# Moving the attention and head transposes from TensorE to DMA transposes of 16-bit planes, with the PSUM banks and the deferred pipeline regrouped

A Trainium2 kernel in Tile, reviewed for correctness before it was run.

## The reference

~~~python
import jax, jax.numpy as jnp
from jax import lax
import numpy as np
D_MODEL = 2048
BATCH = 1
SEQ = 256
DEPTH = 1
N_HEADS_A = D_MODEL // 256
HEAD_DIM_A = 128
WIDTH_A = N_HEADS_A * HEAD_DIM_A
MOBA_BLOCK = 256
MOBA_TOPK = 3
Q_CHUNK = 128
SGU_WIDTH = D_MODEL // 2
SGU_GROUPS = 8
SGU_GROUP_DIM = SGU_WIDTH // SGU_GROUPS
SGU_CHUNK = 128
N_MEM = 256
N_HEADS_M = 4
HEAD_DIM_M = D_MODEL // 8
WIDTH_M = N_HEADS_M * HEAD_DIM_M
D_FF = -(-8 * D_MODEL // (3 * 256)) * 256
N_BRANCH = 3
W_IN_COLS = 3 * WIDTH_A + 2 * SGU_WIDTH + WIDTH_M + N_BRANCH * D_MODEL
SPLITS = [WIDTH_A, 2 * WIDTH_A, 3 * WIDTH_A, 3 * WIDTH_A + SGU_WIDTH,
          3 * WIDTH_A + 2 * SGU_WIDTH, 3 * WIDTH_A + 2 * SGU_WIDTH + WIDTH_M]
NEG_INF = -1e30
EPS = 1e-6
kernel_name = 'hybrid_moba_gmlp_memxattn_block'
def rmsnorm(x, g):
    xf = x.astype(jnp.float32)
    y = xf * lax.rsqrt(jnp.mean(xf * xf, axis=-1, keepdims=True) + EPS)
    return (y * g.astype(jnp.float32)).astype(x.dtype)
def alibi_slopes(n_heads):
    return 2.0 ** (-8.0 * jnp.arange(1, n_heads + 1, dtype=jnp.float32) / n_heads)
def moba_attention(q, k, v):
    B, H, S, dh = q.shape
    nb = -(-S // MOBA_BLOCK)
    pad = nb * MOBA_BLOCK - S
    kb = jnp.pad(k, ((0, 0), (0, 0), (0, pad), (0, 0))).reshape(B, H, nb, MOBA_BLOCK, dh)
    vb = jnp.pad(v, ((0, 0), (0, 0), (0, pad), (0, 0))).reshape(B, H, nb, MOBA_BLOCK, dh)
    slopes = alibi_slopes(H)
    q = q * dh ** -0.5
    kmean = jnp.mean(kb.astype(jnp.float32), axis=3)
    gate = jnp.einsum('bhtd,bhnd->bhtn', q.astype(jnp.float32), kmean)
    q_block = jnp.arange(S) // MOBA_BLOCK
    past = jnp.arange(nb)[None, :] < q_block[:, None]
    gate = jnp.where(past, gate, NEG_INF)
    n_sel = min(MOBA_TOPK, nb)
    _, sel = lax.top_k(gate, n_sel)
    nq = S // Q_CHUNK
    qc = jnp.moveaxis(q.reshape(B, H, nq, Q_CHUNK, dh), 2, 0)
    selc = jnp.moveaxis(sel.reshape(B, H, nq, Q_CHUNK, n_sel), 2, 0)
    bi = jnp.arange(B)[:, None, None, None]
    hi = jnp.arange(H)[None, :, None, None]
    def one_chunk(args):
        qi, si, c = args
        t = c * Q_CHUNK + jnp.arange(Q_CHUNK)
        own = (c * Q_CHUNK) // MOBA_BLOCK
        k_sel = kb[bi, hi, si]
        v_sel = vb[bi, hi, si]
        s_pos = si[..., None] * MOBA_BLOCK + jnp.arange(MOBA_BLOCK)
        sc_sel = jnp.einsum('bhqd,bhqnkd->bhqnk', qi, k_sel).astype(jnp.float32)
        dist_sel = (t[None, None, :, None, None] - s_pos).astype(jnp.float32)
        sc_sel = sc_sel - slopes[None, :, None, None, None] * dist_sel
        valid = jnp.arange(n_sel) < own
        sc_sel = jnp.where(valid[:, None], sc_sel, NEG_INF)
        k_own = lax.dynamic_index_in_dim(kb, own, axis=2, keepdims=False)
        v_own = lax.dynamic_index_in_dim(vb, own, axis=2, keepdims=False)
        o_pos = own * MOBA_BLOCK + jnp.arange(MOBA_BLOCK)
        dist_own = (t[:, None] - o_pos[None, :]).astype(jnp.float32)
        sc_own = jnp.einsum('bhqd,bhkd->bhqk', qi, k_own).astype(jnp.float32)
        sc_own = jnp.where(dist_own >= 0, sc_own - slopes[None, :, None, None] * dist_own, NEG_INF)
        sc = jnp.concatenate([sc_sel.reshape(B, H, Q_CHUNK, n_sel * MOBA_BLOCK), sc_own], axis=-1)
        p = jax.nn.softmax(sc, axis=-1).astype(v.dtype)
        p_sel = p[..., :n_sel * MOBA_BLOCK].reshape(B, H, Q_CHUNK, n_sel, MOBA_BLOCK)
        p_own = p[..., n_sel * MOBA_BLOCK:]
        return (jnp.einsum('bhqnk,bhqnkd->bhqd', p_sel, v_sel)
                + jnp.einsum('bhqk,bhkd->bhqd', p_own, v_own))
    out = lax.map(one_chunk, (qc, selc, jnp.arange(nq)))
    return jnp.moveaxis(out, 0, 2).reshape(B, H, S, dh)
def spatial_gating(u, v, g, w_s, b_s):
    B, S, _ = u.shape
    u = jax.nn.gelu(u)
    v = rmsnorm(jax.nn.gelu(v), g)
    nc = S // SGU_CHUNK
    vc = v.reshape(B, nc, SGU_CHUNK, SGU_GROUPS, SGU_GROUP_DIM)
    w = w_s * jnp.tril(jnp.ones((SGU_CHUNK, SGU_CHUNK), dtype=w_s.dtype))
    mixed = jnp.einsum('gts,bnsgc->bntgc', w, vc) + b_s.T[None, None, :, :, None]
    return u * mixed.reshape(B, S, SGU_WIDTH)
def memory_attention(qm, km, vm):
    sc = jnp.einsum('bshd,bmhd->bhsm', qm, km).astype(jnp.float32) * HEAD_DIM_M ** -0.5
    p = jax.nn.softmax(sc, axis=-1).astype(vm.dtype)
    return jnp.einsum('bhsm,bmhd->bshd', p, vm)
def setup_inputs(seed: int = 0) -> dict:
    key = jax.random.key(seed)
    ks = jax.random.split(key, 20)
    f32 = jnp.float32
    def nrm(k, shape, fan_in):
        return jax.random.normal(k, shape, f32) * fan_in ** -0.5
    def gain(k, shape):
        return 1.0 + 0.01 * jax.random.normal(k, shape, f32)
    return {
        'x': jax.random.normal(ks[0], (BATCH, SEQ, D_MODEL), f32),
        'mem': jax.random.normal(ks[1], (BATCH, N_MEM, D_MODEL), f32),
        'g_mix': gain(ks[2], (DEPTH, D_MODEL)),
        'w_in': nrm(ks[3], (DEPTH, D_MODEL, W_IN_COLS), D_MODEL),
        'gq_a': gain(ks[4], (DEPTH, HEAD_DIM_A)),
        'gk_a': gain(ks[5], (DEPTH, HEAD_DIM_A)),
        'g_sgu': gain(ks[6], (DEPTH, SGU_WIDTH)),
        'w_sgu': nrm(ks[7], (DEPTH, SGU_GROUPS, SGU_CHUNK, SGU_CHUNK), SGU_CHUNK),
        'b_sgu': gain(ks[8], (DEPTH, SGU_GROUPS, SGU_CHUNK)),
        'gq_m': gain(ks[9], (DEPTH, HEAD_DIM_M)),
        'gk_m': gain(ks[10], (DEPTH, HEAD_DIM_M)),
        'g_mem': gain(ks[11], (DEPTH, D_MODEL)),
        'w_mem_kv': nrm(ks[12], (DEPTH, D_MODEL, 2 * WIDTH_M), D_MODEL),
        'w_branch': nrm(ks[13], (DEPTH, N_BRANCH, WIDTH_A, D_MODEL), WIDTH_A),
        'w_out': nrm(ks[14], (DEPTH, D_MODEL, D_MODEL), D_MODEL),
        'g_ffn': gain(ks[15], (DEPTH, D_MODEL)),
        'w_gate_up': nrm(ks[16], (DEPTH, D_MODEL, 2 * D_FF), D_MODEL),
        'w_down': nrm(ks[17], (DEPTH, D_FF, D_MODEL), D_FF),
    }
def reference(x, mem, g_mix, w_in, gq_a, gk_a, g_sgu, w_sgu, b_sgu, gq_m, gk_m, g_mem,
              w_mem_kv, w_branch, w_out, g_ffn, w_gate_up, w_down):
    B, S, _ = x.shape
    M = mem.shape[1]
    for l in range(DEPTH):
        h = rmsnorm(x, g_mix[l])
        z = h @ w_in[l]
        qa, ka, va, ub, vb, qm, gates = jnp.split(z, SPLITS, axis=-1)
        qa = rmsnorm(qa.reshape(B, S, N_HEADS_A, HEAD_DIM_A), gq_a[l]).transpose(0, 2, 1, 3)
        ka = rmsnorm(ka.reshape(B, S, N_HEADS_A, HEAD_DIM_A), gk_a[l]).transpose(0, 2, 1, 3)
        va = va.reshape(B, S, N_HEADS_A, HEAD_DIM_A).transpose(0, 2, 1, 3)
        ya = moba_attention(qa, ka, va).transpose(0, 2, 1, 3).reshape(B, S, WIDTH_A)
        yb = spatial_gating(ub, vb, g_sgu[l], w_sgu[l], b_sgu[l])
        kvm = rmsnorm(mem, g_mem[l]) @ w_mem_kv[l]
        km, vm = jnp.split(kvm, 2, axis=-1)
        km = rmsnorm(km.reshape(B, M, N_HEADS_M, HEAD_DIM_M), gk_m[l])
        vm = vm.reshape(B, M, N_HEADS_M, HEAD_DIM_M)
        qm = rmsnorm(qm.reshape(B, S, N_HEADS_M, HEAD_DIM_M), gq_m[l])
        ym = memory_attention(qm, km, vm).reshape(B, S, WIDTH_M)
        ga, gb, gm = jnp.split(jax.nn.sigmoid(gates), N_BRANCH, axis=-1)
        merged = (ga * (ya @ w_branch[l, 0]) + gb * (yb @ w_branch[l, 1])
                  + gm * (ym @ w_branch[l, 2]))
        x = x + merged @ w_out[l]
        hf = rmsnorm(x, g_ffn[l])
        gt, up = jnp.split(hf @ w_gate_up[l], 2, axis=-1)
        x = x + (jax.nn.silu(gt) * up) @ w_down[l]
    return x
_first_inputs = setup_inputs
def setup_inputs(seed=0):
    import zlib
    import numpy as np
    out = dict(_first_inputs(seed))
    spreads = {}
    factors = {'g_mix': 8.0,
     'gq_a': 8.0,
     'gk_a': 8.0,
     'g_sgu': 8.0,
     'b_sgu': 8.0,
     'gq_m': 8.0,
     'gk_m': 8.0,
     'g_mem': 8.0,
     'g_ffn': 8.0}
    for name, (base, spread) in spreads.items():
        noise = np.random.default_rng([zlib.crc32(name.encode()), seed]).standard_normal(out[name].shape)
        drawn = base * np.exp(spread * noise) if base else spread * noise
        out[name] = __import__('jax').numpy.asarray(drawn.astype(out[name].dtype))
    for name, factor in factors.items():
        out[name] = (out[name] * factor).astype(out[name].dtype)
    return out
_narrow_inputs = setup_inputs
def setup_inputs(seed=0):
    out = dict(_narrow_inputs(seed))
    wider = {'gq_a': 5.14,
     'gk_a': 4.36,
     'g_sgu': 8.7,
     'b_sgu': 6.76,
     'gq_m': 4.72,
     'gk_m': 4.47,
     'g_mem': 4.82,
     'g_ffn': 5.66}
    for name, times in wider.items():
        mean = out[name].mean()
        out[name] = (mean + times * (out[name] - mean)).astype(out[name].dtype)
    return out
_drawn_inputs = setup_inputs
def setup_inputs(seed=0):
    import zlib
    import numpy as np
    out = dict(_drawn_inputs(seed))
    spreads = {}
    factors = {}
    for name, (base, spread) in spreads.items():
        noise = np.random.default_rng([zlib.crc32(name.encode()), seed]).standard_normal(out[name].shape)
        drawn = base * np.exp(spread * noise) if base else spread * noise
        out[name] = __import__('jax').numpy.asarray(drawn.astype(out[name].dtype))
    for name, factor in factors.items():
        out[name] = (out[name] * factor).astype(out[name].dtype)
    return out
~~~

## The kernel before

This version passed the check below.

~~~python
import math
from collections import deque
from contextlib import ExitStack
import concourse.bass as bass
import concourse.tile as tile
from concourse import mybir
from concourse._compat import with_exitstack
F32 = mybir.dt.float32
F32R = mybir.dt.float32r
U16 = mybir.dt.uint16
AF = mybir.ActivationFunctionType
ALU = mybir.AluOpType
AX = mybir.AxisListType
P = 128
S = 256
NT = S // P
D = 2048
KD = D // P
NC = 512
HA = 8
HM = 4
WA = 1024
DFF = 5632
NFF = DFF // NC
EPS = 1e-6
COL_Q, COL_K, COL_V, COL_U, COL_VB, COL_QM, COL_G = 0, 1024, 2048, 3072, 4096, 5120, 6144
NK = 2
GAIN_NAMES = ["g_mem", "g_mix", "g_ffn", "gq_a", "gk_a", "gq_m", "gk_m", "b_sgu"]
GAINS = {"mem": 0, "mix": 16, "ffn": 32, "qa": 48, "ka": 49, "qm": 50, "km": 52, "b": 54}
NGAIN = 62
@with_exitstack
def hybrid_block(ctx: ExitStack, tc: tile.TileContext, x, xT, memr, memT_in, gains, g_sgu, w_sguT, w_in, w_mem_kv,
                 w_branch, w_out, w_gate_up, w_down, out):
    nc = tc.nc
    cp = ctx.enter_context(tc.tile_pool(name="cp", bufs=1))
    big = ctx.enter_context(tc.tile_pool(name="big", bufs=14))
    wk = ctx.enter_context(tc.tile_pool(name="wk", bufs=12))
    wr = ctx.enter_context(tc.tile_pool(name="wr", bufs=6))
    wsp = ctx.enter_context(tc.tile_pool(name="wsp", bufs=4))
    st = ctx.enter_context(tc.tile_pool(name="st", bufs=8))
    tr = ctx.enter_context(tc.tile_pool(name="tr", bufs=2))
    ps_acc = ctx.enter_context(tc.tile_pool(name="ps_acc", bufs=4, space=bass.MemoryType.PSUM))
    ps_tp = ctx.enter_context(tc.tile_pool(name="ps_tp", bufs=2, space=bass.MemoryType.PSUM))
    ps_sm = ctx.enter_context(tc.tile_pool(name="ps_sm", bufs=2, space=bass.MemoryType.PSUM))
    def bigt(shape, dtype=F32, nm="big"):
        return big.tile(shape, dtype, tag="big", name=nm)
    def quad(nm):
        return bigt([P, 2, 4, S], F32R, nm)
    def wkt(nm="wk"):
        return wk.tile([P, NC], F32, tag="wk", name=nm)
    def stt(n, nm="st"):
        return st.tile([P, 16], F32, tag="st", name=nm)[:, :n]
    def acct():
        return ps_acc.tile([P, NC], F32, tag="acc", name="acc")
    def tpt():
        return ps_tp.tile([P, NC], F32, tag="tp", name="tp")
    def smt():
        return ps_sm.tile([P, NC], F32, tag="sm", name="sm")
    def rawt():
        return wr.tile([P, NK * NC], F32, tag="raw", name="raw")
    gT = cp.tile([P, NGAIN], F32, name="gT")
    nc.scalar.dma_start(gT, gains)
    ident = cp.tile([P, P], F32, name="ident")
    nc.gpsimd.memset(ident, 0.0)
    nc.gpsimd.affine_select(out=ident, in_=ident, compare_op=ALU.not_equal, fill=1.0, base=0,
                            pattern=[[-1, P]], channel_multiplier=1)
    mhalf = cp.tile([P, 16], F32, name="mhalf")
    nc.vector.memset(mhalf, -0.5)
    warm = cp.tile([P, 16], F32, name="warm")
    nc.scalar.activation(warm, mhalf, AF.Copy)
    for nm, n, s in (("qa", 1, 128.0 ** -0.5), ("qm", 2, 256.0 ** -0.5), ("b", 8, 0.5)):
        o = GAINS[nm]
        nc.vector.tensor_scalar_mul(gT[:, o:o + n], gT[:, o:o + n], s)
    dist = cp.tile([P, 3 * P], F32, name="dist")
    nc.gpsimd.iota(dist[:, 0:P], pattern=[[-1, P]], base=0, channel_multiplier=1,
                   allow_small_or_imprecise_dtypes=True)
    nc.gpsimd.iota(dist[:, P:3 * P], pattern=[[-1, 2 * P]], base=P, channel_multiplier=1,
                   allow_small_or_imprecise_dtypes=True)
    nc.gpsimd.affine_select(out=dist[:, 0:P], in_=dist[:, 0:P], compare_op=ALU.is_ge, fill=1e33, base=0,
                            pattern=[[-1, P]], channel_multiplier=1)
    nc.gpsimd.affine_select(out=dist[:, P:3 * P], in_=dist[:, P:3 * P], compare_op=ALU.is_ge, fill=1e33, base=P,
                            pattern=[[-1, 2 * P]], channel_multiplier=1)
    def gcol(nm, i=0):
        return gT[:, GAINS[nm] + i:GAINS[nm] + i + 1]
    def rpow(dst, src):
        nc.gpsimd.tensor_tensor(out=dst, in0=src, in1=mhalf[:, :src.shape[1]], op=ALU.pow)
    later, clock = deque(), [0]
    def defer(f, units=1):
        later.append((clock[0] + units, f))
    def tick():
        clock[0] += 1
        if later and later[0][0] < clock[0]:
            later.popleft()[1]()
    def flush():
        while later:
            later.popleft()[1]()
    def split_evac(hi, lo, src, scale):
        if isinstance(scale, float):
            nc.scalar.activation(hi, src, AF.Copy, scale=scale)
        else:
            nc.scalar.activation(hi, src, AF.Identity, scale=scale)
        nc.vector.scalar_tensor_tensor(lo, src, scale, hi.bitcast(F32), op0=ALU.mult, op1=ALU.subtract)
    def split_w(raw, hi, lo):
        nc.scalar.activation(hi, raw, AF.Copy)
        nc.vector.tensor_tensor(out=lo, in0=raw, in1=hi.bitcast(F32), op=ALU.subtract)
    def unit_tiles():
        raw = rawt()
        hi = wsp.tile([P, NK, NC], F32R, tag="whi", name="whi")
        lo = wsp.tile([P, NK, NC], F32R, tag="wlo", name="wlo")
        return raw.rearrange("p (k n) -> p k n", k=NK), hi, lo
    def load_w(src):
        raw, hi, lo = unit_tiles()
        nc.sync.dma_start(raw, src.rearrange("p (k n) -> p k n", k=NK))
        split_w(raw, hi, lo)
        return hi, lo
    def product(src, quads, first=None, last=False):
        accs = [acct() for _ in range(NT)]
        nk = 4 * len(quads)
        def mms(k, t, hi, lo):
            q, i = quads[k // 4], k % NK
            a_hi = q[:, 0, k % 4, t * P:(t + 1) * P]
            a_lo = q[:, 1, k % 4, t * P:(t + 1) * P]
            nc.tensor.matmul(accs[t], a_hi, hi[:, i, :], start=(k == 0), stop=False)
            nc.tensor.matmul(accs[t], a_hi, lo[:, i, :], start=False, stop=False)
            nc.tensor.matmul(accs[t], a_lo, hi[:, i, :], start=False, stop=(k == nk - 1))
        if last:
            units = [load_w(src[u]) for u in range(nk // NK)]
            for t in range(NT):
                for k in range(nk):
                    mms(k, t, *units[k // NK])
            return accs
        for u in range(nk // NK):
            hi, lo = first(u, src[u]) if first else load_w(src[u])
            tick()
            for k in range(u * NK, (u + 1) * NK):
                for t in range(NT):
                    mms(k, t, hi, lo)
        return accs
    def to_quad(nm, tiles, c0=0, scale=None, wait=4):
        q = quad(nm)
        turned = tr.tile([P, 2, 4, S], U16, tag="tr", name="turned")
        def turn_planes():
            for t in range(NT):
                planes = wk.tile([P, 2, NC], U16, tag="wk", name="planes")
                words = tiles[t][:, c0:c0 + NC].bitcast(U16).rearrange("p (n h) -> p h n", h=2)
                nc.vector.tensor_copy(planes, words)
                for h in range(2):
                    nc.sync.dma_start_transpose(turned[:, h, :, t * P:(t + 1) * P], planes[:, h, :])
        def join():
            v = tr.tile([P, 4, S], F32, tag="v", name="v", bufs=1)
            nc.scalar.activation(v.bitcast(U16).rearrange("p c (s h) -> p h c s", h=2), turned, AF.Copy)
            if scale is None:
                split_evac(q[:, 0, :, :], q[:, 1, :, :], v, 1.0)
            else:
                for c in range(4):
                    split_evac(q[:, 0, c, :], q[:, 1, c, :], v[:, c, :], scale(c0 // P + c))
        defer(turn_planes)
        defer(join, wait)
        return q
    def quad_in(src, i, q, g):
        raw = rawt().rearrange("p (c s) -> p c s", c=4)
        nc.sync.dma_start(raw, src[:, 4 * i:4 * (i + 1), :])
        for c in range(4):
            split_evac(q[:, 0, c, :], q[:, 1, c, :], raw[:, c, :], gcol(g, 4 * i + c))
    def row_rstd(stats, r):
        mv = stt(2, "mv")
        nc.vector.bn_aggr(mv, stats)
        ms = stt(1, "ms")
        nc.vector.scalar_tensor_tensor(ms, mv[:, 0:1], mv[:, 0:1], mv[:, 1:2], op0=ALU.mult, op1=ALU.add)
        nc.vector.tensor_scalar_add(ms, ms, EPS)
        rpow(r, ms)
    def rows_rstd(src, nm):
        rs = [cp.tile([P, 1], F32, name=f"rstd_{nm}{t}") for t in range(NT)]
        def go(t):
            stats = st.tile([P, D // NC, 6], F32, tag="bn", name="bn", bufs=4)
            for h in range(2):
                raw = rawt()
                nc.sync.dma_start(raw, src[t * P:(t + 1) * P, h * 2 * NC:(h + 1) * 2 * NC])
                for c in range(2):
                    nc.vector.bn_stats(stats[:, 2 * h + c, :], raw[:, c * NC:(c + 1) * NC])
            row_rstd(stats, rs[t])
        for t in range(NT):
            defer(lambda t=t: go(t))
        return rs
    def head_norm(acc, rstd, hd):
        nh = NC // hd
        y = wkt("y")
        nc.scalar.activation(y, acc, AF.Identity, scale=rstd)
        sq = wkt("sq")
        nc.scalar.activation(sq, acc, AF.Square, scale=rstd)
        ss = stt(nh, "ss")
        nc.vector.tensor_reduce(out=ss, in_=sq.rearrange("p (h d) -> p h d", h=nh), axis=AX.X, op=ALU.add)
        nc.vector.tensor_scalar(ss, ss, 1.0 / hd, EPS, op0=ALU.mult, op1=ALU.add)
        r = stt(nh, "r")
        rpow(r, ss)
        y3 = y.rearrange("p (h d) -> p h d", h=nh)
        nc.vector.tensor_tensor(out=y3, in0=y3, in1=r[:, :, None].to_broadcast([P, nh, hd]), op=ALU.mult)
        return y
    def heads_T(dst, y, c0, t, hd, g):
        ps = tpt().rearrange("p (c s) -> p c s", c=4)
        for c in range(4):
            nc.tensor.transpose(ps[:, c, :], y[:, c * P:(c + 1) * P], ident)
        nj = hd // P
        for j in range(nj):
            nc.scalar.activation(dst[:, c0 + j:c0 + 4:nj, t * P:(t + 1) * P], ps[:, j:4:nj, :], AF.Identity,
                                 scale=gcol(g, j))
    def heads(dst, accs, rs, n, hd, g):
        for t in range(NT):
            y = head_norm(accs[t], rs[t], hd)
            defer(lambda y=y, t=t: heads_T(dst, y, 4 * n, t, hd, g), 2)
    memT = [quad("memT") for _ in range(4)]
    def first(u, src):
        if u:
            if u % 2 == 0:
                quad_in(memT_in, u // 2, memT[u // 2], "mem")
            return load_w(src)
        raw, hi, lo = unit_tiles()
        q, mraw = memT[0], rawt().rearrange("p (c s) -> p c s", c=4)
        src = src.rearrange("p (k n) -> p k n", k=NK)
        nc.sync.dma_start(mraw[:, 0, :], memT_in[:, 0, :])
        nc.sync.dma_start(raw[:, 0, :], src[:, 0, :])
        nc.sync.dma_start(raw[:, 1, :], src[:, 1, :])
        nc.sync.dma_start(mraw[:, 1:4, :], memT_in[:, 1:4, :])
        for c in range(4):
            split_evac(q[:, 0, c, :], q[:, 1, c, :], mraw[:, c, :], gcol("mem", c))
            if c < NK:
                split_w(raw[:, c, :], hi[:, c, :], lo[:, c, :])
        return hi, lo
    kmT = bigt([P, 2 * HM, S], F32, "kmT")
    vm = bigt([P, NT, WA], F32, "vm")
    hT = [quad("hT") for _ in range(4)]
    accs = product(w_mem_kv[0], memT, first=first)
    rstd_m = rows_rstd(memr, "m")
    defer(lambda: heads(kmT, accs, rstd_m, 0, 256, "km"))
    accs1 = product(w_mem_kv[1], memT)
    heads(kmT, accs1, rstd_m, 1, 256, "km")
    for i in range(4):
        defer(lambda i=i: quad_in(xT, i, hT[i], "mix"))
    rstd = rows_rstd(x, "x")
    for n in range(2):
        vaccs = product(w_mem_kv[2 + n], memT)
        for t in range(NT):
            nc.scalar.activation(vm[:, t, n * NC:(n + 1) * NC], vaccs[t], AF.Identity, scale=rstd_m[t])
    flush()
    qmT = bigt([P, 2 * HM, S], F32, "qmT")
    for n in range(2):
        accs = product(w_in[COL_QM // NC + n], hT)
        heads(qmT, accs, rstd, n, 256, "qm")
    def softmax_rows(sc, parts):
        n = len(parts)
        mx, sm, rs = stt(n, "mx"), stt(n, "sum"), stt(n, "rs")
        for i, (a, b) in enumerate(parts):
            nc.vector.tensor_reduce(out=mx[:, i:i + 1], in_=sc[:, a:b], axis=AX.X, op=ALU.max, negate=True)
        for i, (a, b) in enumerate(parts):
            nc.scalar.activation(sc[:, a:b], sc[:, a:b], AF.Exp, bias=mx[:, i:i + 1], accum_out=sm[:, i:i + 1])
        nc.vector.reciprocal(rs, sm)
        for i, (a, b) in enumerate(parts):
            nc.vector.tensor_scalar_mul(sc[:, a:b], sc[:, a:b], rs[:, i:i + 1])
    def pipelined(n, stages):
        for step in range(n + len(stages) - 1):
            for i, f in enumerate(stages):
                if 0 <= step - i < n:
                    defer(lambda f=f, j=step - i: f(j))
    yM = [quad("yM") for _ in range(2)]
    sc_m, pT_m = {}, {}
    def mem_scores(h):
        ps = smt()
        for t in range(NT):
            for j in range(2):
                nc.tensor.matmul(ps[:, t * S:(t + 1) * S], qmT[:, 2 * h + j, t * P:(t + 1) * P],
                                 kmT[:, 2 * h + j, :], start=(j == 0), stop=(j == 1))
        sc_m[h] = sc = wkt("sc")
        nc.scalar.activation(sc, ps, AF.Copy)
        softmax_rows(sc, [(0, S), (S, 2 * S)])
    def mem_turn(h):
        sc = sc_m.pop(h)
        pt = tpt().rearrange("p (m s) -> p m s", m=2)
        for m in range(2):
            for t in range(NT):
                nc.tensor.transpose(pt[:, m, t * P:(t + 1) * P], sc[:, t * S + m * P:t * S + (m + 1) * P], ident)
        pT_m[h] = pT = wkt("pT").rearrange("p (m s) -> p m s", m=2)
        nc.vector.tensor_copy(pT, pt)
    def mem_values(h):
        pT = pT_m.pop(h)
        pv = smt().rearrange("p (j s) -> p j s", j=2)
        for j in range(2):
            for m in range(2):
                nc.tensor.matmul(pv[:, j, :], vm[:, m, h * 256 + j * P:h * 256 + (j + 1) * P], pT[:, m, :],
                                 start=(m == 0), stop=(m == 1))
        q, c = yM[h // 2], 2 * (h % 2)
        split_evac(q[:, 0, c:c + 2, :], q[:, 1, c:c + 2, :], pv, 1.0)
    pipelined(HM, (mem_scores, mem_turn, mem_values))
    qT = bigt([P, HA, S], F32, "qT")
    kT = bigt([P, HA, S], F32, "kT")
    va = bigt([P, NT, WA], F32, "va")
    for dst, col, g in ((qT, COL_Q, "qa"), (kT, COL_K, "ka")):
        for n in range(2):
            accs = product(w_in[col // NC + n], hT)
            heads(dst, accs, rstd, n, P, g)
    for n in range(2):
        accs = product(w_in[COL_V // NC + n], hT)
        for t in range(NT):
            nc.scalar.activation(va[:, t, n * NC:(n + 1) * NC], accs[t], AF.Identity, scale=rstd[t])
    yA = [quad("yA") for _ in range(2)]
    sc_a, pT_a = {}, {}
    def scores(h):
        ps = smt()
        nc.tensor.matmul(ps[:, 0:P], qT[:, h, 0:P], kT[:, h, 0:P], start=True, stop=True)
        nc.tensor.matmul(ps[:, P:3 * P], qT[:, h, P:S], kT[:, h, :], start=True, stop=True)
        sc_a[h] = sc = wkt("sc")
        nc.vector.scalar_tensor_tensor(sc[:, :3 * P], dist, -(2.0 ** (-8.0 * (h + 1) / HA)), ps[:, :3 * P],
                                       op0=ALU.mult, op1=ALU.add)
        softmax_rows(sc, [(0, P), (P, 3 * P)])
    def turn(h):
        sc = sc_a.pop(h)
        pt = tpt()
        for b in range(3):
            nc.tensor.transpose(pt[:, b * P:(b + 1) * P], sc[:, b * P:(b + 1) * P], ident)
        pT_a[h] = pT = wkt("pT")
        nc.vector.tensor_copy(pT[:, :3 * P], pt[:, :3 * P])
    def values(h):
        pT = pT_a.pop(h)
        pv = smt()[:, :S]
        nc.tensor.matmul(pv, va[:, 0, h * P:(h + 1) * P], pT[:, 0:S], start=True, stop=False)
        nc.tensor.matmul(pv[:, P:S], va[:, 1, h * P:(h + 1) * P], pT[:, S:S + P], start=False, stop=True)
        q, c = yA[h // 4], h % 4
        split_evac(q[:, 0, c, :], q[:, 1, c, :], pv, 1.0)
    pipelined(HA, (scores, turn, values))
    wsT = bigt([P, 8, P], F32, "wsT")
    nc.sync.dma_start(wsT, w_sguT)
    nc.gpsimd.affine_select(out=wsT, in_=wsT, compare_op=ALU.is_ge, fill=0.0, base=0,
                            pattern=[[0, 8], [1, P]], channel_multiplier=-1)
    g_bc = bigt([P, WA], F32, "g_bc")
    nc.sync.dma_start(g_bc, g_sgu.to_broadcast([P, WA]))
    C0 = math.sqrt(2.0 / math.pi)
    def gelu2(dst, acc, rs):
        y = wkt("y")
        nc.scalar.activation(y, acc, AF.Identity, scale=rs)
        sq = wkt("sq")
        nc.scalar.activation(sq, acc, AF.Square, scale=rs)
        nc.vector.tensor_scalar(sq, sq, 0.044715, 1.0, op0=ALU.mult, op1=ALU.add)
        nc.vector.tensor_tensor(out=sq, in0=sq, in1=y, op=ALU.mult)
        nc.scalar.activation(sq, sq, AF.Tanh, scale=C0)
        nc.vector.scalar_tensor_tensor(dst, sq, 1.0, y, op0=ALU.add, op1=ALU.mult)
    vb = bigt([P, NT, WA], F32, "vb")
    ss_v = [cp.tile([P, 2], F32, name=f"ssv{t}") for t in range(NT)]
    for n in range(2):
        accs = product(w_in[COL_VB // NC + n], hT)
        for t in range(NT):
            v2 = vb[:, t, n * NC:(n + 1) * NC]
            gelu2(v2, accs[t], rstd[t])
            sq = wkt("sq")
            nc.scalar.activation(sq, v2, AF.Square, accum_out=ss_v[t][:, n:n + 1])
    for t in range(NT):
        r = stt(2, "rv")
        nc.vector.tensor_tensor(out=r[:, 0:1], in0=ss_v[t][:, 0:1], in1=ss_v[t][:, 1:2], op=ALU.add)
        nc.vector.tensor_scalar(r[:, 0:1], r[:, 0:1], 0.25 / WA, EPS, op0=ALU.mult, op1=ALU.add)
        rpow(r[:, 1:2], r[:, 0:1])
        nc.vector.tensor_scalar_mul(r[:, 1:2], r[:, 1:2], 0.25)
        nc.vector.scalar_tensor_tensor(vb[:, t, :], vb[:, t, :], r[:, 1:2], g_bc, op0=ALU.mult, op1=ALU.mult)
    ub = bigt([P, NT, WA], F32, "ub")
    yB = [None, None]
    def mix(n, t):
        ps = smt()
        for c in range(4):
            g = 4 * n + c
            nc.tensor.matmul(ps[:, c * P:(c + 1) * P], wsT[:, g, :], vb[:, t, g * P:(g + 1) * P],
                             start=True, stop=True)
        for c in range(4):
            g = 4 * n + c
            u = ub[:, t, g * P:(g + 1) * P]
            nc.vector.scalar_tensor_tensor(u, ps[:, c * P:(c + 1) * P], gcol("b", g), u, op0=ALU.add, op1=ALU.mult)
    for n in range(2):
        accs = product(w_in[COL_U // NC + n], hT)
        for t in range(NT):
            gelu2(ub[:, t, n * NC:(n + 1) * NC], accs[t], rstd[t])
        for t in range(NT):
            defer(lambda n=n, t=t: mix(n, t), 2)
        yB[n] = to_quad("yB", [ub[:, t, :] for t in range(NT)], n * NC)
    mT = []
    for n in range(D // NC):
        gates = []
        for b in range(3):
            accs = product(w_in[(COL_G + b * D) // NC + n], hT)
            gs = []
            for t in range(NT):
                g = wkt("gate")
                nc.scalar.activation(g, accs[t], AF.Sigmoid, scale=rstd[t])
                gs.append(g)
            gates.append(gs)
        if n == 0:
            flush()
        for i, (b, yq) in enumerate(((0, yA), (2, yM), (1, yB))):
            accs = product(w_branch[b, n], yq)
            for t in range(NT):
                nc.vector.tensor_tensor(out=gates[b][t], in0=accs[t], in1=gates[b][t], op=ALU.mult)
                if i:
                    nc.vector.tensor_tensor(out=gates[0][t], in0=gates[0][t], in1=gates[b][t], op=ALU.add)
        mT.append(to_quad("mT", gates[0]))
    xr = [bigt([P, D], F32, f"xr{t}") for t in range(NT)]
    for t in range(NT):
        nc.sync.dma_start(xr[t], x[t * P:(t + 1) * P, :])
    x2T = []
    bn2 = [st.tile([P, D // NC, 6], F32, tag="bn", name="bn", bufs=4) for _ in range(NT)]
    for n in range(D // NC):
        accs = product(w_out[n], mT)
        for t in range(NT):
            xc = xr[t][:, n * NC:(n + 1) * NC]
            nc.vector.tensor_tensor(out=xc, in0=xc, in1=accs[t], op=ALU.add)
            nc.vector.bn_stats(bn2[t][:, n, :], xc)
        x2T.append(to_quad("x2T", xr, n * NC, lambda ch: gcol("ffn", ch)))
    rstd2 = [cp.tile([P, 1], F32, name=f"rstd2_{t}") for t in range(NT)]
    for t in range(NT):
        row_rstd(bn2[t], rstd2[t])
    groups = [range(0, 3), range(3, 6), range(6, 9), range(9, NFF)]
    def hidden(grp):
        quads = []
        for j in grp:
            accs = product(w_gate_up[j], x2T)
            gs = []
            for t in range(NT):
                g = wkt("g")
                nc.scalar.activation(g, accs[t], AF.Sigmoid, scale=rstd2[t])
                nc.vector.scalar_tensor_tensor(g, accs[t], rstd2[t], g, op0=ALU.mult, op1=ALU.mult)
                gs.append(g)
            accs = product(w_gate_up[NFF + j], x2T)
            for t in range(NT):
                nc.vector.scalar_tensor_tensor(gs[t], accs[t], rstd2[t], gs[t], op0=ALU.mult, op1=ALU.mult)
            quads.append(to_quad("actT", gs))
        return quads
    def back(grp, actT):
        u0 = 4 * grp[0] // NK
        end = grp is groups[-1]
        for n in range(D // NC):
            fin = end and n == D // NC - 1
            accs = product(w_down[n, u0:u0 + 4 * len(grp) // NK], actT, last=fin)
            for t in range(NT):
                xc = xr[t][:, n * NC:(n + 1) * NC]
                for h in (slice(0, S), slice(S, NC)) if fin else (slice(None),):
                    nc.vector.tensor_tensor(out=xc[:, h], in0=xc[:, h], in1=accs[t][:, h], op=ALU.add)
                    if end:
                        nc.sync.dma_start(out[t * P:(t + 1) * P, n * NC:(n + 1) * NC][:, h], xc[:, h])
    held = None
    for grp in groups:
        quads = hidden(grp)
        if held:
            back(*held)
        held = (grp, quads)
    back(*held)
    flush()
def kernel(**inputs):
    import numpy as _np
    import concourse.bacc as _bacc
    import concourse.tile as _tile
    from concourse import mybir as _mybir
    from concourse.bass_utils import run_bass_kernel_spmd as _run
    def columns(a):
        return a.reshape(-1, P).T
    def turned(a):
        return a.reshape(S, KD, P).transpose(2, 1, 0)
    def units(w):
        k, n = w.shape
        return w.reshape(k // (NK * P), NK, P, n // NC, NC).transpose(3, 0, 2, 1, 4).reshape(
            n // NC, k // (NK * P), P, NK * NC)
    a = {k: _np.asarray(v) for k, v in inputs.items()}
    ins = {
        "x": a["x"][0],
        "xT": turned(a["x"][0]),
        "mem": a["mem"][0],
        "memT": turned(a["mem"][0]),
        "gains": _np.concatenate([columns(a[nm][0]) for nm in GAIN_NAMES], axis=1),
        "g_sgu": a["g_sgu"],
        "w_sguT": a["w_sgu"][0].transpose(2, 0, 1),
        "w_in": units(a["w_in"][0]),
        "w_mem_kv": units(a["w_mem_kv"][0]),
        "w_branch": _np.stack([units(w) for w in a["w_branch"][0]]),
        "w_out": units(a["w_out"][0]),
        "w_gate_up": units(a["w_gate_up"][0]),
        "w_down": units(a["w_down"][0]),
    }
    nc = _bacc.Bacc("TRN2", target_bir_lowering=False, num_devices=1)
    arrays, args = {}, []
    for name, v in ins.items():
        v = _np.ascontiguousarray(v)
        arrays[f"in_{name}_dram"] = v
        args.append(nc.dram_tensor(f"in_{name}_dram", v.shape, _mybir.dt.from_np(v.dtype), kind="ExternalInput").ap())
    args.append(nc.dram_tensor("out_0_dram", (S, D), _mybir.dt.float32, kind="ExternalOutput").ap())
    with _tile.TileContext(nc) as tc:
        hybrid_block(tc, *args)
    r = _run(nc, [arrays], core_ids=[0])
    return r.results[0]["out_0_dram"].reshape(1, S, D)
~~~

## The change

The change takes the remaining fp32 transposes (normalised q/k heads, memory-attention probabilities, self-attention probabilities) off TensorE. It sends them down the path that `to_quad` already used: split each fp32 word into two uint16 planes, transpose each plane by DMA, and interleave the halves again with a ScalarE copy. That path is factored into `turn_start` and `turn_end`, and a join stage is added to both attention pipelines to give the DMA time to land. The identity matrix and the two-bank transpose pool go away, and the freed PSUM banks go to the product accumulators.

~~~diff
--- before.py
+++ after.py
@@ -38,10 +38,9 @@
     wr = ctx.enter_context(tc.tile_pool(name="wr", bufs=6))
     wsp = ctx.enter_context(tc.tile_pool(name="wsp", bufs=4))
     st = ctx.enter_context(tc.tile_pool(name="st", bufs=8))
     tr = ctx.enter_context(tc.tile_pool(name="tr", bufs=2))
-    ps_acc = ctx.enter_context(tc.tile_pool(name="ps_acc", bufs=4, space=bass.MemoryType.PSUM))
-    ps_tp = ctx.enter_context(tc.tile_pool(name="ps_tp", bufs=2, space=bass.MemoryType.PSUM))
+    ps_acc = ctx.enter_context(tc.tile_pool(name="ps_acc", bufs=6, space=bass.MemoryType.PSUM))
     ps_sm = ctx.enter_context(tc.tile_pool(name="ps_sm", bufs=2, space=bass.MemoryType.PSUM))
     def bigt(shape, dtype=F32, nm="big"):
         return big.tile(shape, dtype, tag="big", name=nm)
     def quad(nm):
@@ -51,20 +50,14 @@
     def stt(n, nm="st"):
         return st.tile([P, 16], F32, tag="st", name=nm)[:, :n]
     def acct():
         return ps_acc.tile([P, NC], F32, tag="acc", name="acc")
-    def tpt():
-        return ps_tp.tile([P, NC], F32, tag="tp", name="tp")
     def smt():
         return ps_sm.tile([P, NC], F32, tag="sm", name="sm")
     def rawt():
         return wr.tile([P, NK * NC], F32, tag="raw", name="raw")
     gT = cp.tile([P, NGAIN], F32, name="gT")
     nc.scalar.dma_start(gT, gains)
-    ident = cp.tile([P, P], F32, name="ident")
-    nc.gpsimd.memset(ident, 0.0)
-    nc.gpsimd.affine_select(out=ident, in_=ident, compare_op=ALU.not_equal, fill=1.0, base=0,
-                            pattern=[[-1, P]], channel_multiplier=1)
     mhalf = cp.tile([P, 16], F32, name="mhalf")
     nc.vector.memset(mhalf, -0.5)
     warm = cp.tile([P, 16], F32, name="warm")
     nc.scalar.activation(warm, mhalf, AF.Copy)
@@ -135,28 +128,32 @@
             for k in range(u * NK, (u + 1) * NK):
                 for t in range(NT):
                     mms(k, t, hi, lo)
         return accs
+    def turn_start(dst, src):
+        n = src.shape[1]
+        planes = wk.tile([P, 2, NC], U16, tag="wk", name="planes")[:, :, :n]
+        nc.vector.tensor_copy(planes, src.bitcast(U16).rearrange("p (n h) -> p h n", h=2))
+        for h in range(2):
+            nc.sync.dma_start_transpose(dst[:, h], planes[:, h, :])
+    def turn_end(dst, planes):
+        nc.scalar.activation(dst.bitcast(U16).rearrange("p c (s h) -> p h c s", h=2), planes, AF.Copy)
     def to_quad(nm, tiles, c0=0, scale=None, wait=4):
         q = quad(nm)
         turned = tr.tile([P, 2, 4, S], U16, tag="tr", name="turned")
-        def turn_planes():
-            for t in range(NT):
-                planes = wk.tile([P, 2, NC], U16, tag="wk", name="planes")
-                words = tiles[t][:, c0:c0 + NC].bitcast(U16).rearrange("p (n h) -> p h n", h=2)
-                nc.vector.tensor_copy(planes, words)
-                for h in range(2):
-                    nc.sync.dma_start_transpose(turned[:, h, :, t * P:(t + 1) * P], planes[:, h, :])
-        def join():
+        def begin():
+            for t in range(NT):
+                turn_start(turned[:, :, :, t * P:(t + 1) * P], tiles[t][:, c0:c0 + NC])
+        def end():
             v = tr.tile([P, 4, S], F32, tag="v", name="v", bufs=1)
-            nc.scalar.activation(v.bitcast(U16).rearrange("p c (s h) -> p h c s", h=2), turned, AF.Copy)
+            turn_end(v, turned)
             if scale is None:
                 split_evac(q[:, 0, :, :], q[:, 1, :, :], v, 1.0)
             else:
                 for c in range(4):
                     split_evac(q[:, 0, c, :], q[:, 1, c, :], v[:, c, :], scale(c0 // P + c))
-        defer(turn_planes)
-        defer(join, wait)
+        defer(begin)
+        defer(end, wait)
         return q
     def quad_in(src, i, q, g):
         raw = rawt().rearrange("p (c s) -> p c s", c=4)
         nc.sync.dma_start(raw, src[:, 4 * i:4 * (i + 1), :])
@@ -195,20 +192,22 @@
         rpow(r, ss)
         y3 = y.rearrange("p (h d) -> p h d", h=nh)
         nc.vector.tensor_tensor(out=y3, in0=y3, in1=r[:, :, None].to_broadcast([P, nh, hd]), op=ALU.mult)
         return y
-    def heads_T(dst, y, c0, t, hd, g):
-        ps = tpt().rearrange("p (c s) -> p c s", c=4)
-        for c in range(4):
-            nc.tensor.transpose(ps[:, c, :], y[:, c * P:(c + 1) * P], ident)
-        nj = hd // P
-        for j in range(nj):
-            nc.scalar.activation(dst[:, c0 + j:c0 + 4:nj, t * P:(t + 1) * P], ps[:, j:4:nj, :], AF.Identity,
-                                 scale=gcol(g, j))
     def heads(dst, accs, rs, n, hd, g):
-        for t in range(NT):
-            y = head_norm(accs[t], rs[t], hd)
-            defer(lambda y=y, t=t: heads_T(dst, y, 4 * n, t, hd, g), 2)
+        turned = tr.tile([P, 2, 4, S], U16, tag="tr", name="turned")
+        ys = [head_norm(accs[t], rs[t], hd) for t in range(NT)]
+        def begin():
+            for t in range(NT):
+                turn_start(turned[:, :, :, t * P:(t + 1) * P], ys[t])
+        def end():
+            d = dst[:, 4 * n:4 * (n + 1), :]
+            turn_end(d, turned)
+            nj = hd // P
+            for j in range(nj):
+                nc.vector.tensor_scalar_mul(d[:, j:4:nj, :], d[:, j:4:nj, :], gcol(g, j))
+        defer(begin)
+        defer(end, 4)
     memT = [quad("memT") for _ in range(4)]
     def first(u, src):
         if u:
             if u % 2 == 0:
@@ -261,9 +260,9 @@
             for i, f in enumerate(stages):
                 if 0 <= step - i < n:
                     defer(lambda f=f, j=step - i: f(j))
     yM = [quad("yM") for _ in range(2)]
-    sc_m, pT_m = {}, {}
+    sc_m, tn_m, pT_m = {}, {}, {}
     def mem_scores(h):
         ps = smt()
         for t in range(NT):
             for j in range(2):
@@ -272,25 +271,23 @@
         sc_m[h] = sc = wkt("sc")
         nc.scalar.activation(sc, ps, AF.Copy)
         softmax_rows(sc, [(0, S), (S, 2 * S)])
     def mem_turn(h):
-        sc = sc_m.pop(h)
-        pt = tpt().rearrange("p (m s) -> p m s", m=2)
-        for m in range(2):
-            for t in range(NT):
-                nc.tensor.transpose(pt[:, m, t * P:(t + 1) * P], sc[:, t * S + m * P:t * S + (m + 1) * P], ident)
-        pT_m[h] = pT = wkt("pT").rearrange("p (m s) -> p m s", m=2)
-        nc.vector.tensor_copy(pT, pt)
+        tn_m[h] = tn = wk.tile([P, 2, 4, P], U16, tag="wk", name="tn")
+        turn_start(tn, sc_m.pop(h))
+    def mem_join(h):
+        pT_m[h] = pT = wkt("pT").rearrange("p (c s) -> p c s", c=4)
+        turn_end(pT, tn_m.pop(h))
     def mem_values(h):
         pT = pT_m.pop(h)
         pv = smt().rearrange("p (j s) -> p j s", j=2)
         for j in range(2):
             for m in range(2):
-                nc.tensor.matmul(pv[:, j, :], vm[:, m, h * 256 + j * P:h * 256 + (j + 1) * P], pT[:, m, :],
+                nc.tensor.matmul(pv[:, j, :], vm[:, m, h * 256 + j * P:h * 256 + (j + 1) * P], pT[:, m:4:2, :],
                                  start=(m == 0), stop=(m == 1))
         q, c = yM[h // 2], 2 * (h % 2)
         split_evac(q[:, 0, c:c + 2, :], q[:, 1, c:c + 2, :], pv, 1.0)
-    pipelined(HM, (mem_scores, mem_turn, mem_values))
+    pipelined(HM, (mem_scores, mem_turn, mem_join, mem_values))
     qT = bigt([P, HA, S], F32, "qT")
     kT = bigt([P, HA, S], F32, "kT")
     va = bigt([P, NT, WA], F32, "va")
     for dst, col, g in ((qT, COL_Q, "qa"), (kT, COL_K, "ka")):
@@ -301,9 +298,9 @@
         accs = product(w_in[COL_V // NC + n], hT)
         for t in range(NT):
             nc.scalar.activation(va[:, t, n * NC:(n + 1) * NC], accs[t], AF.Identity, scale=rstd[t])
     yA = [quad("yA") for _ in range(2)]
-    sc_a, pT_a = {}, {}
+    sc_a, tn_a, pT_a = {}, {}, {}
     def scores(h):
         ps = smt()
         nc.tensor.matmul(ps[:, 0:P], qT[:, h, 0:P], kT[:, h, 0:P], start=True, stop=True)
         nc.tensor.matmul(ps[:, P:3 * P], qT[:, h, P:S], kT[:, h, :], start=True, stop=True)
@@ -311,22 +308,21 @@
         nc.vector.scalar_tensor_tensor(sc[:, :3 * P], dist, -(2.0 ** (-8.0 * (h + 1) / HA)), ps[:, :3 * P],
                                        op0=ALU.mult, op1=ALU.add)
         softmax_rows(sc, [(0, P), (P, 3 * P)])
     def turn(h):
-        sc = sc_a.pop(h)
-        pt = tpt()
-        for b in range(3):
-            nc.tensor.transpose(pt[:, b * P:(b + 1) * P], sc[:, b * P:(b + 1) * P], ident)
+        tn_a[h] = tn = wk.tile([P, 2, 4, P], U16, tag="wk", name="tn")[:, :, :3]
+        turn_start(tn, sc_a.pop(h)[:, :3 * P])
+    def join(h):
         pT_a[h] = pT = wkt("pT")
-        nc.vector.tensor_copy(pT[:, :3 * P], pt[:, :3 * P])
+        turn_end(pT[:, :3 * P].rearrange("p (c s) -> p c s", c=3), tn_a.pop(h))
     def values(h):
         pT = pT_a.pop(h)
         pv = smt()[:, :S]
         nc.tensor.matmul(pv, va[:, 0, h * P:(h + 1) * P], pT[:, 0:S], start=True, stop=False)
         nc.tensor.matmul(pv[:, P:S], va[:, 1, h * P:(h + 1) * P], pT[:, S:S + P], start=False, stop=True)
         q, c = yA[h // 4], h % 4
         split_evac(q[:, 0, c, :], q[:, 1, c, :], pv, 1.0)
-    pipelined(HA, (scores, turn, values))
+    pipelined(HA, (scores, turn, join, values))
     wsT = bigt([P, 8, P], F32, "wsT")
     nc.sync.dma_start(wsT, w_sguT)
     nc.gpsimd.affine_select(out=wsT, in_=wsT, compare_op=ALU.is_ge, fill=0.0, base=0,
                             pattern=[[0, 8], [1, P]], channel_multiplier=-1)
~~~

## The check

The check is the build for the chip, then a run in the instruction-level simulator with its race detector on. The run must end, and the outputs must be finite and agree with the reference within bounds. The ways it can end:

A. it passes
B. a data race: two accesses to the same memory (SBUF, PSUM or DRAM) that nothing orders, a PSUM bank conflict among them
C. a semaphore race: a wait that different increments can meet, or an increment or clear that is not ordered with a wait and can change what the wait sees
D. deadlock or hang: instructions wait on each other for ever, whether the build finds the cycle, the simulator stops, or the run times out
E. NaN or inf turns up in an output or on the way
F. wrong values: finite, but they differ from the reference by more than the check allows
G. a read of memory that was never written or still holds another tile's data, or an access out of bounds
H. the build refuses the kernel: no space, an operand or instruction that the hardware rules do not allow, or a check of the builder such as low-precision accumulation
I. the chip stops the program with an error

## The review, before the run

**wk slots (12), the main deadlock risk.** `planes`, `tn`, `pT`, `sc`, `y` and `sq` share tag `wk`, and `ys` now live until the deferred `begin`. The queue is FIFO and `tick()` pops at most one entry.
- After the first q product (clock 56), `mem_scores(0)`, `mem_scores(1)` and `mem_turn(0)` have run. Live tiles are `sc1`, `tn0` and two `y`.
- Clocks 57–64 run S2 T1 J0 S3 T2 J1 V0 T3. The peak is at most 8, in T2: two `y`, `tn1`, `tn2`, `sc2`, `sc3`, `pT0`, `planes`.
- The second q `heads` starts from 5 live tiles and reaches at most 9 with its `y` and `sq`.
- The next product drains J2 V1 J3 V2 V3 and both q `begin`s.
- Self-attention peaks near 6, plus the `gelu2` temporaries.

Code order itself therefore fits in 12 slots, so no slot cycle exists.

**tr slots (2).** `heads` calls `tr.tile` early, but its first write is in `begin`. FIFO order gives begin, end, begin, end, so only one tile is live in code order.

**big slots (14).** Self-attention now has 32 entries. S7 runs at clock 120, before `ub` is first written, so `qT` and `kT` are released by then. `yA[1]` is first written at clock 123. Occupancy stays at or below 13.

**Producers before consumers.**
- `end` for `kmT` runs at clocks 17 and 21. `end` for `qmT` runs at 45 and 53, and `mem_scores(0)` at 54.
- `qT` and `kT` finish by clock 85, and `scores(0)` runs at 98.
- V7 runs at 129 and the last `yB` end at 137, before the first `w_branch` product.
- All four stages of each pipeline keep scores, turn, join, values in order per head.

**PSUM.** Pools of 6 + 2 fill exactly eight banks. The deferred first `heads` holds two accumulators while `accs1` takes two more, so 4 of 6 are in use. No reference to `tpt` or `ident` remains.

**Layouts.**
- `sc` for memory holds chunk `c = 2*t + m`. `pT[:, m:4:2, :]` selects t = 0 and 1 for one m, giving 256 columns in query order, which matches `pv[:, j, :]`.
- Self-attention slices `tn` to three chunks. `turn_end` reads and writes only those three, and `values` reads columns below 384. Nothing unwritten is read.
- In `heads`, `d[:, j:4:nj, :]` with `gcol(g, j)` gives the same chunk-to-gain mapping as before, for nj = 1 and nj = 2.

**Sizes and alignment.** `tn` as [P, 2, 4, P] uint16 is 2048 bytes, the same as an fp32 `wk` tile. Plane offsets are multiples of 256 bytes. The Trainium skill's "DMA: Bandwidth & Descriptors" page asks for 2-byte data, a partition count that is a multiple of 16 and 32-byte alignment, and all three hold.

**Transpose streams.** The same page warns that transposes on different descriptor streams corrupt each other. Every transpose here is issued by `nc.sync.dma_start_transpose`, so there is one stream.

**Ordering.** DVE writes `planes`, SP DMA reads it and writes `turned` or `tn`, ACT reads that, and PE or DVE reads the result. Each step names a tile, so Tile inserts the waits. The in-place gain multiply has identical input and output patterns, so no partial overlap arises.

**Numerics.** uint16 values are exact through ScalarE's fp32 path, and `to_quad` already relied on this. The transposed words are therefore bit-exact, and the gain is still one fp32 multiply after the transpose.

**Least trusted place.** `mem_values` now passes a 3-D moving operand [P, 2, 128] against a 2-D output [P, 256]. The matmul builder would refuse it if it compared shapes rather than free sizes. Next come two new transpose forms: 384 columns into `[P, 3, P]`, and a contiguous `[P, 4, P]` destination where the proven one had a row step of 256. The element counts agree in all three, and the strided slice steps 256 elements within a partition, which is a legal free-dimension step.

Chances: A 77%, B 3%, C 1%, D 4%, E 1%, F 4%, G 2%, H 7%, I 1%.

Forecast: A.

## The result

The version passed the check. It also gave the right result on a Trainium2 chip.

## Which parts matter

Each of these was run through the same check:

- the change without its part at lines 42 to 56 (from `ps_acc = ctx.enter_context(tc.tile_pool(name="ps_acc", bufs=4, space=b`) of the kernel before: passed the check

## Why

The change lengthens two deferred pipelines, adds `wk` tiles and introduces new access patterns. The version passed the check, so the build accepted every operand, including `pT[:, m:4:2, :]` as a moving operand and the 384-column `turn_start`. What follows is why the rest holds.

**Producer before consumer.** `later` is a FIFO and `tick()` pops only its head. Both `qmT` `heads` calls enqueue `begin` and `end` before `pipelined(HM, ...)` enqueues `mem_scores(0)`. `qT` and `kT` stand in the same relation to `scores(0)`, `kmT` is covered by the `flush()` before `qmT`, and `vm` is written in line before that. The `if n == 0: flush()` line finishes every remaining stage before the first `w_branch` product. Within a pipeline, step `s` queues scores, turn, join and values for falling head numbers, so one head's stages stay in order. A slip would be listing `mem_values` before `mem_join`: `pT_m.pop(h)` would then find no entry.

**`wk`, 12 slots.** Slots go by first write in code order, so a peak within 12 there leaves no cycle. In `mem_turn(2)` the live tiles are two `ys`, `tn1`, `tn2`, `sc2`, `sc3`, `pT0` and `planes`, which is at most 8 at once (the last read of `sc2` comes before the first write of `tn2`). The second q `heads` reaches at most 9. Holding many more `ys` across the pipeline could use up this margin.

**`big`, 14 slots.** The peak around the changed pipelines is 13, when `yA[0]` is first written at clock 107 beside four `hT`, two `yM`, `qT`, `kT`, `va`, `wsT`, `g_bc` and `vb`. `scores(7)` runs at clock 120, inside the first U product, so `qT` and `kT` are free before `ub` is written.

**PSUM.** 6 + 2 banks fill the eight. The run that kept the old pools (4 + 2 + 2) also passed, so four accumulators are enough and the extra two are not needed for correctness. In code order the worst overlap is the deferred `heads(kmT, accs, ...)`: two held banks plus two for `accs1`.

**Layout.** Memory scores hold chunk `2*t + m`. After the transpose, `m:4:2` picks one key block for both query halves. Writing `2*m:2*m+2` instead would have mixed key blocks and given finite wrong values (not run). In `end`, `d[:, j:4:nj, :]` with `gcol(g, j)` keeps the old chunk-to-gain mapping for one and two chunks per head.

**Unwritten bytes.** `sc` in self-attention is written only up to `3 * P`. `turn` slices both sides: `[:, :, :3]` and `[:, :3 * P]`. Passing all of `sc` would have read 128 unwritten columns (not run).

**Bit exactness.** Planes are uint16 and are copied as integers. Every value is below 65536, which fp32 holds exactly, so the rejoined words are unchanged. The gain is then one multiply on VectorE.

**Transpose DMA ordering.** All transposes come from `nc.sync.dma_start_transpose`, so there is one stream. Each step names a tile, and Tile places the waits.

The evidence does not settle how much slack the `wait` of 4 gives in time, nor whether the change is faster. It also does not show whether fewer `wk` or `big` slots would still build.

## On a chip

A simulator pass alone may leave open the silent corruption that the Trainium skill's "DMA: Bandwidth & Descriptors" page describes for two transposing streams in flight at once; in the code every transpose is issued from SP, so there is only one stream. The version was also run on a Trainium2 chip and gave the right result. No timing is shown.

## The review in hindsight

The review was right. The deciding steps were the counts of live `wk` tiles (at most 8, then at most 9, of 12) and the check that chunk `c = 2*t + m` matches `pT[:, m:4:2, :]`. Those closed two likely faults of such a change, a slot deadlock and a permuted layout.

Its order-of-production argument rested on clock numbers. They are correct, but the FIFO queue and the `flush()` calls before `qmT` and at `n == 0` prove the same thing without them and would survive a change in product sizes.

Its bound for `big`, "at or below 13", is correct but was stated without the list of live tiles. The least trusted place, the 3-D moving operand against a 2-D output, was a fair doubt about the builder that the printed code could not close and the run did.

## What to carry to other kernels

When a transpose moves from TensorE to DMA and gains a join stage, count the live tiles per tag over the longer pipeline in code order, including tiles that a deferred closure keeps alive. Then redo the chunk order, because the old code could place each block freely in PSUM while the new one inherits the source's column order. Slice the source to its written columns, move the words as 16-bit integer planes so the copy stays exact, and check that all transposing DMAs are on one stream, or that the later stream waits for the earlier one's full completion count, as the Trainium skill's "DMA: Bandwidth & Descriptors" page asks.
